# A change to a kernel

A Trainium2 kernel in raw Bass. Each change is traced through the code before it is run; then its result is given, and at the end why.

## The inputs

From the reference program:

~~~python
D_MODEL = 1024
BATCH = 1
SEQ = 512
DEPTH = 2
HEAD_DIM = 64
N_HEADS_TOTAL = D_MODEL // HEAD_DIM
N_HEADS_A = N_HEADS_TOTAL // 4
N_HEADS_B = N_HEADS_TOTAL // 4
N_HEADS_C = N_HEADS_TOTAL // 2
N_KV_C = N_HEADS_C // 4
N_IDX_HEADS = 4
IDX_DIM = HEAD_DIM
TOPK_MAX = 256
WINDOW = 128
BLOCK = 128
ROPE_THETA = 10000.0
NORM_EPS = 1e-6
MIX_WIDTH = N_HEADS_TOTAL * HEAD_DIM
D_FF = -(-8 * D_MODEL // (3 * 256)) * 256
_COLS = (N_HEADS_A * HEAD_DIM, HEAD_DIM, HEAD_DIM,
         N_IDX_HEADS * IDX_DIM, IDX_DIM, N_IDX_HEADS,
         N_HEADS_B * HEAD_DIM, N_HEADS_B * HEAD_DIM, N_HEADS_B * HEAD_DIM,
         N_HEADS_C * HEAD_DIM, N_KV_C * HEAD_DIM, N_KV_C * HEAD_DIM)
IN_COLS = sum(_COLS)
CHUNK = 64
Q_BLOCK = 128
RMS_EPS = 1e-6
SUBLN_EPS = 1e-5
D_MIX = D_MODEL
D_FF_2 = 4 * D_MODEL
DA_WIDTH = D_MIX // 4
DA_V = 64
DA_HEADS = DA_WIDTH // DA_V
DA_QK = DA_V // 2
MLA_WIDTH = D_MIX // 4
MLA_V = 64
MLA_HEADS = MLA_WIDTH // MLA_V
MLA_NOPE = 64
def setup_inputs(seed=0):
    out = dict(first_inputs(seed))
    for name, value in second_inputs(seed + 1).items():
        if name != "x":
            out[name + "_2"] = value
    return out
def setup_inputs(seed=0):
    import zlib
    import numpy as np
    out = dict(_drawn_inputs(seed))
    spreads = {}
    factors = {'ln1': 3.907,
     'ln2': 6.288,
     'qn_a': 8.0,
     'kn_a': 8.0,
     'qn_c': 8.0,
     'kn_c': 8.0,
     'sinks': 22.199,
     'g_out': 5.52,
     'norm_g_2': 16.191,
     'diff_lambda_2': 8.0,
     'diff_subln_g_2': 200.0,
     'mla_q_norm_g_2': 64.0,
     'mla_kv_norm_g_2': 60.127,
     'conv_b_2': 60.176,
     'ssm_norm_g_2': 64.0,
     'b_ada_2': 3.57,
     'a_log_2': 2.69,
     'd_skip_2': 64.0}
    for name, (base, spread) in spreads.items():
        noise = np.random.default_rng([zlib.crc32(name.encode()), seed]).standard_normal(out[name].shape)
        drawn = base * np.exp(spread * noise) if base else spread * noise
        out[name] = jnp.asarray(drawn.astype(out[name].dtype))
    for name, factor in factors.items():
        out[name] = (out[name] * factor).astype(out[name].dtype)
    return out
~~~

## The kernel

This version passes the check below. Parts that the changes do not touch are left out, as marked.

~~~python
import math
from contextlib import ExitStack
import numpy as np
import concourse.bass as bass
from concourse import mybir
F32 = mybir.dt.float32
I32 = mybir.dt.int32
ALU = mybir.AluOpType
ACT = mybir.ActivationFunctionType
AX = mybir.AxisListType
P = 128
SEQ = 512
D = 1024
DEPTH = 2
KT = D // P
QT = SEQ // P
HD = 64
# ... lines 18 to 27 left out
PIECE = 256
PIECES = 6 * D // PIECE
LAYERS = 2 * DEPTH
# ... lines 31 to 44 left out
SIDES = (slice(0, HALF), slice(HALF, SEQ))
X_DVE, X_POOL = (0, 1, 3, 4, 6), (2, 5, 7)
# ... lines 47 to 56 stand in the diff
C_N = C_MISC + 16
def constants():
    c = np.zeros((P, C_N), np.float32)
    i = np.arange(P)
    c[:, C_IDENT:C_IDENT + P] = np.eye(P)
# ... lines 62 to 70 left out
    c[:, C_STRICTNEG:C_STRICTNEG + P] = np.where(i[:, None] < i[None, :], 0, NEG)
    c[:, C_CAUSALNEG:C_CAUSALNEG + P] = np.where(i[None, :] <= i[:, None], 0, NEG)
    c[:, C_BAND:C_BAND + P] = np.where(i[None, :] > i[:, None], 0, NEG)
    c[:, C_BAND + P:C_BAND + 2 * P] = np.where(i[None, :] <= i[:, None], 0, NEG)
    for m in range(16):
        c[64 + m + 16, C_ROTM + 64 + m] = -1
        c[64 + m, C_ROTM + 64 + m + 16] = 1
    c[:, C_DELTA:C_DELTA + P] = np.eye(P)
    c[:, C_CHUNK + SEQ - P:C_CHUNK + SEQ] = np.where(i[None, :] // 64 <= i[:, None] // 64, 0, NEG)
    inv = (1.0 / (np.float32(10000.0) ** (np.arange(0, HD, 2, dtype=np.float32) / np.float32(HD)))).astype(np.float32)
    ang = np.arange(SEQ, dtype=np.float32)[None, :] * inv[i % 32][:, None]
    c[:, C_COS:C_COS + SEQ] = np.cos(ang)
# ... lines 83 to 89 stand in the diff
    for l in range(DEPTH):
        m[:, 2 + l] = 0.8 - 0.6 * np.exp(-0.3 * l)
    inv2 = (1.0 / (np.float32(10000.0) ** (np.arange(0, 32, 2, dtype=np.float32) / np.float32(32)))).astype(np.float32)
    m[64:96, 4] = inv2[np.arange(32) % 16]
    return c
class Signal:
    def __init__(self, sem, per, base=0):
        self.sem, self.per, self.base, self.seen = sem, per, base, 0
    def up(self):
        self.seen += 1
        return self.sem, 1
    def now(self):
        return self.sem, self.base + self.seen
    def after(self, l, k):
        return self.sem, l * self.per + (self.base + k)
    def check(self, times):
        assert self.seen == times * self.per, (self.sem, self.seen, self.per)
class Chain:
    def __init__(self, sem):
        self.sem, self.n = sem, 0
    def up(self):
        self.n += 1
        return self.sem, 1
    def last(self):
        return self.sem, self.n
class Banks:
    def __init__(self, full, free, base):
        self.full, self.free, self.uses = full, free, list(base)
        self.where, self.turn = {}, {}
    def add(self, job, group):
        t = self.turn.get(group, 0)
        self.turn[group] = t + 1
# ... lines 122 to 131 left out
    def ready(self, l, job):
        b, n = self.where[(l,) + job]
        return self.full[b], n + 1
    def taken(self, l, job):
        b, n = self.where[(l,) + job]
        return self.free[b], n + 1
# ... lines 138 to 150 left out
    kind, h, nh, i = group
# ... lines 152 to 221 left out
def ffn_slabs(blk):
    out = []
    for u in FFN1 if blk == 1 else FFN2:
        if slab_of(blk, u) not in out:
# ... lines 226 to 245 stand in the diff
    return o
def order1(l):
# ... lines 248 to 276 left out
    mods = []
# ... lines 278 to 304 left out
        for st in steps:
# ... lines 306 to 314 left out
def jobs1(st):
    kind = st[0]
# ... lines 317 to 330 left out
    if kind in ("sc", "idx"):
# ... lines 332 to 338 left out
    if kind in ("pss", "rope", "ot", "bot"):
        return [(st, SMALL)]
    if kind in ("mg", "mp"):
        return [(st, SIDE if st[1] < MOD_FIRST else SMALL)]
# ... lines 343 to 349 stand in the diff
V2_N = W_LAM + 128
V_LN1, V_LN2, V_QNA, V_KNA, V_QNC, V_KNC, V_SINK, V_GOUT, V1_N = 0, 8, 16, 17, 18, 19, 20, 28, 36
S_C = 0
S_BIAS = S_C + 2 * KT
S_V1 = S_BIAS + LAYERS * 6 * KT
S_V2 = S_V1 + DEPTH * V1_N
S_N = S_V2 + DEPTH * V2_N
# ... lines 357 to 371 left out
    return next(k for k, t in enumerate(TURNS2) if t >= g)
# ... lines 373 to 394 left out
def order2(l):
# ... lines 396 to 409 left out
    for h in range(10):
# ... lines 411 to 416 left out
        if 0 <= h - 2 < 8:
            scans.append([("yo", h - 2)])
# ... lines 419 to 437 left out
    o += ffn_steps(FFN2, 1, l < DEPTH - 1, sums)
    o += [(s, 1, n) for s in ("ys", "yg") for n in (KT - 2, KT - 1)] + [("post", 1)]
    return o
STEPS2 = [order2(l) for l in range(DEPTH)]
SLABS2 = ([("xbc", 0), ("bv", 0), ("cq", 0), ("z", 0), ("mix", 0), ("aqk", 0)]
          + [("wo", s) for s in range(2)] + ffn_slabs(2))
LAST2 = {("xbc", 0): ("proj", 9), ("bv", 0): ("projv", 3), ("cq", 0): ("proj", 3), ("z", 0): ("proj", 13),
         ("mix", 0): ("mv", 3), ("aqk", 0): ("proj", 17)}
# ... lines 446 to 455 left out
def jobs2(st):
    kind = st[0]
# ... lines 458 to 467 left out
    if kind in ("xd", "G"):
# ... lines 469 to 471 left out
    if kind in ("cqss", "kvss", "kr", "mqr", "dtt"):
        return [(st, OUT + SMALL)]
    if kind in ("sn", "ot"):
# ... lines 475 to 478 left out
        return [(st + (j,), TURN[j:j + 1]) for j in range(len(chunks_of(GROUPS2[st[1]])))]
# ... lines 480 to 486 stand in the diff
def pieces_behind(blk):
    out, q = {}, 0
    slabs = ffn_slabs(blk)
    for n, key in enumerate(slabs):
        out[key] = list(range(q, min(4 * n, 2 * PIECES)))
        q = min(4 * n, 2 * PIECES)
    assert q == 2 * PIECES
# ... lines 494 to 497 left out
for _l in range(DEPTH):
    for _key in ([("mod", s) for s in range(MOD_FIRST)] if _l == 0 else []) + SLABS1:
        ALL_SLABS.append((1, _l) + _key)
        if _l == 0 and _key == ("qb", 0):
            ALL_SLABS += [(1, 0, "mod", s) for s in range(MOD_FIRST, MOD_SLABS)]
for _l in range(DEPTH):
    ALL_SLABS += [(2, _l) + _key for _key in SLABS2]
class Slabs:
    def __init__(self, block, landed):
        self.landed, self.block = landed, block
        self.at = {key: (n % RING, 16 * (n // RING + 1)) for n, key in enumerate(ALL_SLABS)}
    def slot(self, l, key):
        return self.at[(self.block, l) + key][0]
    def ready(self, l, key):
        slot, count = self.at[(self.block, l) + key]
        return self.landed[slot], count
def build(nc, A, out):
    ctx = ExitStack()
    with ctx:
        def sb(name, shape, dt=F32):
            return ctx.enter_context(nc.sbuf_tensor(name, shape, dt))
        def sem(name):
            return ctx.enter_context(nc.semaphore(name))
        cst = sb("cst", [P, C_N])
# ... lines 522 to 529 left out
        sqb = sb("sqb", [P, 2, SEQ])
# ... lines 531 to 535 left out
        modN = sb("modN", [P, 6 * KT])
# ... lines 537 to 539 left out
        bias4 = small[:, S_BIAS:S_BIAS + LAYERS * 6 * KT].rearrange("p (l j) -> p l j", l=LAYERS)
        vall1 = small[:, S_V1:S_V1 + DEPTH * V1_N].rearrange("p (l j) -> p l j", l=DEPTH)
        vall2 = small[:, S_V2:S_V2 + DEPTH * V2_N].rearrange("p (l j) -> p l j", l=DEPTH)
        modT = sb("modT", [P, 6 * KT])
        c4 = sb("c4", [P, LAYERS, KT])
# ... lines 545 to 556 left out
        bank = [ctx.enter_context(nc.psum_tensor(f"bank{i}", [P, SEQ], F32)) for i in range(8)]
        stage = [sel[:, 2 * j:2 * j + 2, :].rearrange("p (k a) n -> p k (a n)", k=1).rearrange(
# ... lines 559 to 564 stand in the diff
        flat_vt = VT[:, :, :].rearrange("p a b -> p (a b)")
        turned = [quarters(flat_vt[:, 0:1024], 4), quarters(flat_vt[:, 1024:2048], 4),
# ... lines 567 to 602 left out
        ones = cst[:, C_ONES:C_ONES + P]
# ... lines 604 to 634 left out
        full = [sem(f"bank_full{i}") for i in range(8)]
        free = [sem(f"bank_free{i}") for i in range(8)]
        landed = [sem(f"slab_landed{i}") for i in range(RING)]
        held = sem("held")
        cst_in, small_in, ident_in = sem("cst_in"), sem("small_in"), sem("ident_in")
        cz_clear, cz_ready = sem("cz_clear"), sem("cz_ready")
        mod_row = sem("mod_row")
        mod_rest = sem("mod_rest")
        x_in = sem("x_in")
        out_done = sem("out_done")
        pos_ready = sem("pos_ready")
        c_exp, c_ready = sem("c_exp"), sem("c_ready")
        x_turned, out_ready = sem("x_turned"), (sem("out_ready0"), sem("out_ready1"))
        pool_order = Chain(sem("pool_order"))
        dve_order, act_order = Chain(sem("dve_order")), Chain(sem("act_order"))
        def sig(name, per, base=0):
            return Signal(sem(name), per, base)
        s1 = dict(
# ... lines 653 to 665 left out
            sx=sig("slab_sums", len(FFN1)), ud=sig("chunk_done", len(OPEN1)), ht=sig("h_turned", 16),
            gd=sig("gate_done", FT1), ut=sig("hidden_turned", FT1 // 2),
# ... lines 668 to 673 stand in the diff
        ml2 = [Signal(s, 16 * PIECES, 16 * PIECES * DEPTH) for s in mland]
        bk1 = plan_banks(STEPS1, jobs1, full, free, [1] * 8)
        sl1, sl2 = Slabs(1, landed), Slabs(2, landed)
        block = ctx.enter_context(nc.Block())
        bk2 = plan_banks(STEPS2, jobs2, full, free, bk1.uses)
# ... lines 679 to 700 left out
        pos_in = sem("pos_in")
        @block.sync
        def _(sp):
            sp.dma_start(small[:, :], A["small"]).then_inc(small_in, 16)
            sp.dma_start(cst[:, 0:2 * P], A["consts"][:, 0:2 * P]).then_inc(ident_in, 16)
# ... lines 706 to 711 left out
            for n, (blk, l, kind, s) in enumerate(ALL_SLABS):
# ... lines 713 to 717 left out
                if n == RING - 1:
                    sp.dma_start(cst[:, 2 * P:C_N], A["consts"][:, 2 * P:C_N]).then_inc(cst_in, 16)
                if blk == 1:
                    for p in BEHIND1.get((kind, s), ()):
                        if p == 0:
                            sp.wait_ge(*bk1.ready(l, ("wo", 1, 0, 0)))
                        if p >= 2:
                            sp.wait_ge(*ma1.after(l, p - 1))
                        piece(l, p)
                elif l < DEPTH - 1:
                    for p in BEHIND2.get((kind, s), ()):
                        if p == 0:
                            sp.wait_ge(*bk2.ready(l, ("wo", 1, 0, 0)))
                        if p >= 2:
                            sp.wait_ge(*ma2.after(l, p - 1))
# ... lines 733 to 739 left out
        def _(pool):
# ... lines 741 to 767 left out
            for l in range(DEPTH):
                for st in STEPS1[l]:
                    kind = st[0]
                    if kind == "pss":
# ... lines 772 to 776 left out
                        pool.wait_ge(*s1["pa"].now())
                    elif kind == "rope":
                        n = st[1]
                        pool.wait_ge(*bk1.ready(l, st))
                        pool.tensor_tensor(PT[:, n, :], PT[:, n, :], cst[:, C_COS:C_COS + SEQ], ALU.mult).then_inc(
# ... lines 782 to 798 left out
                if l == 0:
                    pool.wait_ge(mod_rest, 1)
                    pool.dma_start(posi[64:96, :], A["positions_2"].broadcast_to([32, SEQ])).then_inc(pos_in, 16)
            total = tmp[:, 0, :]
            def add_squares(l, w, n):
                c = SIDES[w] if w < 2 else slice(0, SEQ)
                pool.wait_ge(*s2["psq"].after(l, NS2 + KT * w + n + 1))
                if n > 1:
                    pool.wait_ge(*s2["sa"].now())
# ... lines 808 to 830 left out
        def _(pe):
# ... lines 832 to 838 left out
            def gemm(dst, lhs, rhs, n, ready=None):
                for k in range(n):
                    if ready:
# ... lines 842 to 852 stand in the diff
                b11, b21, b22, f1, (f2, f3, f4) = moving(blk, u)
                kp = chunk((HALF1, HALF2)[blk - 1], u)[1]
                into = [bank[bk.bank(l, product(u, j))] for j in range(4)]
# ... lines 856 to 863 left out
                pe.wait_ge(*landed_at)
                if first:
                    pe.wait_ge(*bk.before(l, product(u, 0)))
                mm = part(0, 0, a11, b11, first, last, left_at)
                if last:
                    mm.then_inc(full[bk.bank(l, product(u, 0))], 1)
                if first:
                    pe.wait_ge(*bk.before(l, product(u, 3)))
                part(3, 0, a12, b21, first, False)
                pe.wait_ge(*sums_at)
                if first:
                    pe.wait_ge(*bk.before(l, product(u, 1)))
                part(1, 0, e2, f2, first, False)
                mm = part(1, HALF, a21, f3, False, last)
                if last:
                    mm.then_inc(full[bk.bank(l, product(u, 1))], 1)
                if first:
                    pe.wait_ge(*bk.before(l, product(u, 2)))
                part(2, 0, e1, f1, first, False)
                mm = part(2, HALF, a22, f4, False, last)
                if last:
                    mm.then_inc(full[bk.bank(l, product(u, 2))], 1)
                mm = part(3, HALF, e4, b22, False, last)
                if last:
                    mm.then_inc(full[bk.bank(l, product(u, 3))], 1)
                else:
                    mm.then_inc(*s["ud"].up())
            def first_pair(blk, l, rest):
                bk, s, sl = (bk1, s1, sl1) if blk == 1 else (bk2, s2, sl2)
# ... lines 893 to 912 left out
                for n, u in enumerate(units):
                    pe.wait_ge(*bk.before(l, product(u, 1)))
                    part(n, 1, HALF, w[n][2], f3, False, lambda k: s["ht"].after(l, k + 1))
                for n, u in enumerate(units):
                    pe.wait_ge(*bk.before(l, product(u, 2)))
# ... lines 918 to 924 left out
            for l in range(DEPTH):
                for st in STEPS1[l]:
# ... lines 927 to 929 left out
                            pe.wait_ge(*bk1.before(l, job))
                    home = bk1.bank(l, st) if bk1.has(l, st) else None
# ... lines 932 to 938 stand in the diff
                        left = None
# ... lines 940 to 948 left out
                    elif kind == "mg":
# ... lines 950 to 952 left out
                        for k in range(KT):
                            r = 32 * (k % 4)
                            mm = pe.matmul(dst[r:r + 32, :], cz[:, k, :], w8[:, k, :], start=(k < 4), stop=(k >= 4),
                                           tile_position=(0, r))
                        mm.then_inc(*done)
                    elif kind == "mp":
# ... lines 959 to 963 left out
                        mm.then_inc(*done)
                    elif kind == "ns":
# ... lines 966 to 969 left out
                        mm.then_inc(*done)
# ... lines 971 to 985 left out
                    elif kind == "projv":
# ... lines 987 to 989 left out
                        gemm(dst[:, 0:V_N], lambda k: hT[:, k, P * i:P * i + P], lambda k: w8[:, k, 0:V_N],
                             KT).then_inc(*done)
                    elif kind == "pss":
                        pe.wait_ge(*s1["psq"].after(l, normed_at[st[1]] + 1))
                        pe.matmul(dst[:, :], bd64, sqb[:, normed_at[st[1]] % 2, :], start=True,
                                  stop=True).then_inc(*done)
                    elif kind == "rope":
# ... lines 997 to 1001 left out
                        pe.matmul(dst[:, :], cst[:, C_ROT64:C_ROT64 + P], PT[:, n, :], start=True,
                                  stop=True).then_inc(*done)
# ... lines 1004 to 1034 left out
                    elif kind == "bpv":
# ... lines 1036 to 1043 left out
                        mm.then_inc(*done)
                    elif kind == "bot":
# ... lines 1046 to 1049 left out
                        mm.then_inc(*done)
                    elif kind == "sc":
# ... lines 1052 to 1057 left out
                        for h in range(h0, h0 + nh):
                            p = slice(HD * (h % 2), HD * (h % 2) + HD)
                            b = bk1.bank(l, st + (("even", "odd")[h % 2],))
                            at = n * ((h - h0) // 2)
# ... lines 1062 to 1077 left out
                    elif kind == "pv":
# ... lines 1079 to 1090 left out
                        mm.then_inc(*done)
                    elif kind == "ot":
# ... lines 1093 to 1096 left out
                        mm.then_inc(*done)
                    elif kind == "wo":
# ... lines 1099 to 1108 left out
                        gemm(dst[:, c], lambda k: w4[:, k, P * n:P * n + P],
                             lambda k: (OC if s == 0 else hT)[:, k, c], 4).then_inc(*done)
            for l in range(DEPTH):
                for st in STEPS2[l]:
# ... lines 1113 to 1115 left out
                            pe.wait_ge(*bk2.before(l, job))
                    home = bk2.bank(l, st) if bk2.has(l, st) else None
# ... lines 1118 to 1124 stand in the diff
                        left = None
                        if u[0] == "dn" and u[2] == 0:
# ... lines 1127 to 1134 left out
                    elif kind == "ns":
                        c, q = (SIDES[st[2]], KT * (1 + st[2])) if st[1] else (slice(0, SEQ), 0)
                        for k in range(KT):
                            pe.wait_ge(*s2["sq"].after(l, q + k + 1))
                            mm = pe.matmul(dst[:, c], ones, hT[:, k, c], start=(k == 0), stop=(k == KT - 1))
                        mm.then_inc(*done)
                    elif kind in ("pj", "proj"):
# ... lines 1142 to 1148 left out
                        if n == 3:
                            pe.sem_inc(held, 1)
                            gemm(dst[64:96, :], lambda k: w[:, k, c:c + 32], lambda k: hT[:, k, :],
                                 KT).then_inc(*done)
# ... lines 1153 to 1162 left out
                    elif kind == "projv":
# ... lines 1164 to 1166 left out
                        gemm(dst[:, 0:264], lambda k: hT[:, k, P * i:P * i + P], lambda k: w8[:, k, 0:264],
                             KT).then_inc(*done)
                    elif kind in ("cqss", "kvss", "sn"):
                        q = [n for n, (job, _) in enumerate(SUMS2) if job == st]
                        for k in q:
                            pe.wait_ge(*s2["psq"].after(l, k + 1))
                            mm = pe.matmul(dst[:, :], ones, sqb[:, k % 2, :], start=(k == q[0]), stop=(k == q[-1]))
                            mm.then_inc(*(done if k == q[-1] else s2["sqr"].up()))
                    elif kind in ("kr", "mqr"):
# ... lines 1176 to 1178 left out
                        pe.matmul(dst[64:96, :], cst[64:96, C_ROTM + 64:C_ROTM + 96], U[64:96, t, :], start=True,
                                  stop=True).then_inc(*done)
                    elif kind in ("mq", "mk", "mv"):
                        base = ring[:, sl2.slot(l, ("mix", 0)), :]
                        pe.wait_ge(*sl2.ready(l, ("mix", 0)))
                        if kind == "mq":
# ... lines 1185 to 1187 left out
                            gemm(dst[0:96, :], lambda k: w[:, k, 96 * h:96 * h + 96], lambda k: U[:, CQ + k, :],
                                 2).then_inc(*done)
                        elif kind == "mk":
                            h = st[1]
                            pe.wait_ge(*s2["hn"].after(l, 3))
                            pe.matmul(dst[0:64, :], base[:, 768 + P * h:768 + P * h + 64], U[:, CKV, :],
                                      start=True, stop=True).then_inc(*done)
                        else:
# ... lines 1196 to 1198 left out
                            pe.matmul(dst[:, 0:256].rearrange("p (h c) -> p h c", h=4),
                                      U[:, CKV, P * i:P * i + P], v, start=True, stop=True).then_inc(*done)
                    elif kind == "dtt":
# ... lines 1202 to 1204 left out
                        mm.then_inc(*done)
                    elif kind == "sc":
# ... lines 1207 to 1210 left out
                        if c == "m":
                            pe.wait_ge(*s2["mr"].after(l, 5))
                            pe.wait_ge(*bk2.taken(l, ("mk", 3)))
                            for hh in range(nh):
                                b = banks[hh % 2]
                                at = n * (hh // 2)
# ... lines 1217 to 1247 left out
                    elif kind == "pv":
# ... lines 1249 to 1260 left out
                        mm.then_inc(*done)
                    elif kind == "ot":
# ... lines 1263 to 1267 left out
                        mm.then_inc(*done)
                    elif kind == "xd":
# ... lines 1270 to 1272 left out
                        mm.then_inc(*done)
                    elif kind == "G":
                        _, g, s = st
                        p = slice(64 * g, 64 * g + 64)
                        pe.matmul(dst[:, P * s:SEQ], U[p, BC, P * s:P * s + P], U[p, CC, P * s:SEQ], start=True,
                                  stop=True).then_inc(*done)
                    elif kind == "da":
# ... lines 1280 to 1284 left out
                        pe.matmul(dst[:, :], cst[0:8, C_SELH + P * h:C_SELH + P * h + P], dtf[:, :], start=True,
                                  stop=True).then_inc(*done)
                    elif kind == "y":
# ... lines 1288 to 1293 left out
                        mm.then_inc(*done)
                    elif kind == "wo":
# ... lines 1296 to 1306 left out
                        gemm(dst[:, c], lambda k: w4[:, k, P * n:P * n + P], lambda k: right[k][:, c], 4).then_inc(*done)
                    elif kind == "post":
                        w, c = (2, slice(0, SEQ)) if st[1] else (st[2], SIDES[st[2]])
                        pe.wait_ge(*s2["sa"].after(l, (KT - 1) * (w + 1)))
                        pe.matmul(dst[:, c], ones, tmp[:, 0, c], start=True, stop=True).then_inc(*done)
            for half in range(2):
                for t in range(4):
                    pe.wait_ge(*x_ready(DEPTH - 1, 4 * half + t))
                for i in range(QT):
                    b = 2 * i + half
                    pe.wait_ge(free[b], final[b])
# ... lines 1318 to 1321 left out
        def _(act):
            def first_product(bk, sets, l, u):
                n = sets.index(u[:3])
                act.wait_ge(*bk.ready(l, product(u, 0)))
                if n >= 2:
                    act.wait_ge(*bk.taken(l, ("p",) + sets[n - 2] + (3,)))
                b = bk.bank(l, product(u, 0))
                act.activation(first[n % 2], bank[b][:, 0:HALF], ACT.Copy).then_inc(free[b], 1)
# ... lines 1330 to 1333 left out
            for l in range(DEPTH):
                act.preload_act_table_set("natural_log_exp_and_others")
                act.sem_clear(act_order.sem)
                act_order.n = 0
                for st in STEPS1[l]:
# ... lines 1339 to 1359 left out
                    elif kind == "nh":
# ... lines 1361 to 1366 left out
                        for n, k in enumerate(ORDER[w]):
                            act.wait_ge(*s1["xn"].after(l, q + n + 1))
                            act.activation(hT[:, k, c], hT[:, k, c], ACT.Identity,
                                           bias=modT[:, 24 * w + k:24 * w + k + 1],
# ... lines 1371 to 1392 left out
                    elif kind == "pss":
# ... lines 1394 to 1398 left out
                        act.activation(nw[:, k % 2, :], src[:, :], ACT.Identity,
                                       bias=cst[:, C_MISC + 5:C_MISC + 6], scale=-0.5 / HD).then_inc(
# ... lines 1401 to 1438 left out
                    elif kind == "bpv":
# ... lines 1440 to 1445 left out
                        at = sqb[:, h // 2, :].rearrange("p (j d) -> p j d", j=4)[:, :, HD * (h % 2):HD * (h % 2) + HD]
# ... lines 1447 to 1526 left out
            for l in range(DEPTH):
                act.preload_act_table_set("natural_log_exp_and_others")
                act.sem_clear(act_order.sem)
                act_order.n = 0
                def squares(q, src):
# ... lines 1532 to 1543 left out
                    act.activation(sqb[:, q % 2, c], src, ACT.Square).then_inc(*s2["psq"].up())
                def root(job, r, scale, e, done, c=slice(0, SEQ)):
                    act.wait_ge(*bk2.ready(l, job))
                    b = bk2.bank(l, job)
                    act.activation(rb[:, r, c], bank[b][:, c], ACT.Ln, bias=e, scale=scale).then_inc(free[b], 1)
                    act.wait_ge(*bk2.taken(l, job))
                    act.activation(rb[:, r, c], rb[:, r, c], ACT.Exp, scale=-0.5).then_inc(*done)
                for st in STEPS2[l]:
# ... lines 1552 to 1559 left out
                    elif kind == "nq":
                        for k in range(KT):
                            act.wait_ge(*(x_ready(l - 1, k) if l else s1["xd"].after(DEPTH - 1, k // 2 + 1)))
# ... lines 1563 to 1570 left out
                    elif kind == "nh":
# ... lines 1572 to 1575 left out
                        for n, k in enumerate(ORDER[w]):
                            act.wait_ge(*s2["xn"].after(l, q + n + 1))
                            act.activation(hT[:, k, c], hT[:, k, c], ACT.Identity,
                                           bias=modT[:, 24 * w + k:24 * w + k + 1],
# ... lines 1580 to 1603 left out
                    elif kind == "dt":
# ... lines 1605 to 1607 left out
                        act.activation(dtu[:, :, :], dtu[:, :, :], ACT.Ln, bias=ones[:, 0:1]).then_inc(
# ... lines 1609 to 1636 left out
                    elif kind == "tp":
# ... lines 1638 to 1640 left out
                        for part, (a, z) in enumerate(chunks_of(GROUPS2[g])):
                            job = st + (part,)
                            act.wait_ge(*bk2.ready(l, job))
                            act.activation(rowT[g % 2][:, P * a:P * z], bank[bk2.bank(l, job)][:, 0:P * (z - a)],
                                           ACT.Copy).then_inc(free[bk2.bank(l, job)], 1)
# ... lines 1646 to 1706 left out
                    elif kind == "ys":
                        w, n = st[1:3]
                        if w == 0:
                            s = st[3]
                            act.wait_ge(*s2["wd"].after(l, KT * s + n + 1))
# ... lines 1712 to 1717 stand in the diff
                        act.wait_ge(*s2["psq"].after(l, NS2 + 2 * KT + n + 1))
                        act.activation(y_tile(n), y_tile(n), ACT.Copy, scale=modG[:, 1, n:n + 1]).then_inc(*s2["yg"].up())
# ... lines 1720 to 1737 left out
        def _(dve):
            def link(ins):
                ins.then_inc(*dve_order.up())
                dve.wait_ge(*dve_order.last())
            for t in range(KT):
                dve.wait_ge(full[t], 1)
                dve.tensor_copy(xT[:, t, :], bank[t][:, :]).then_inc(free[t], 1)
            dve.wait_ge(c_exp, 1)
            link(dve.tensor_scalar(csc[:, :, :], csc[:, :, :], 1.0, None, ALU.add))
# ... lines 1747 to 1756 stand in the diff
                    if j == 0:
                        ins = dve.tensor_scalar(a, w[:, k, :], c[:, j:j + 1], None, ALU.mult)
                    else:
                        ins = dve.scalar_tensor_tensor(a, w[:, k, :], c[:, j:j + 1], a, ALU.mult, ALU.add)
                    if k < KT // 2 - 1:
# ... lines 1762 to 1767 stand in the diff
                link(dve.tensor_tensor(b12, b12, b11, ALU.subtract))
                link(dve.tensor_tensor(t[0], b22, b12, ALU.subtract))
                dve.tensor_tensor(t[2], b21, t[0], ALU.subtract).then_inc(*ready)
            def turn_first(l, s):
                lo, hi = hT[:, 0:4, :], hT[:, 4:8, :]
                t, ht = turned, s["ht"]
# ... lines 1774 to 1786 left out
            def recombine(bk, l, u, left=None, right=None):
                b = [bank[bk.bank(l, product(u, j))] for j in range(4)]
                f = [free[bk.bank(l, product(u, j))] for j in range(4)]
                dve.wait_ge(*bk.taken(l, product(u, 0)))
                dve.wait_ge(*bk.ready(l, product(u, 1)))
                link(dve.tensor_tensor(sum2, b[1][:, 0:HALF], first[set_turn(bk, u)], ALU.add))
                dve.tensor_tensor(sum3, b[1][:, HALF:SEQ], sum2, ALU.add).then_inc(f[1], 1)
                dve.wait_ge(*bk.taken(l, product(u, 1)))
                dve.wait_ge(*bk.ready(l, product(u, 2)))
# ... lines 1796 to 1799 left out
                dve.wait_ge(*bk.taken(l, product(u, 2)))
                dve.wait_ge(*bk.ready(l, product(u, 3)))
                low, high = (sum2, sum4) if left is None else (left[:, 0:HALF], left[:, HALF:SEQ])
# ... lines 1803 to 1809 stand in the diff
            dve.tensor_copy(cz[:, :, 0:1], c4[:, 0, :].unsqueeze(2)).then_inc(cz_ready, 1)
            dve.wait_ge(cst_in, 16)
# ... lines 1812 to 1815 left out
            for l in range(DEPTH):
                dve.sem_clear(dve_order.sem)
# ... lines 1818 to 1822 left out
                for st in STEPS1[l]:
# ... lines 1824 to 1826 left out
                    freed = (free[home], 1) if home is not None else None
                    if kind == "mp":
                        sl = st[1]
                        dve.wait_ge(*bk1.ready(l, st))
                        dve.tensor_tensor(modT[:, 4 * sl:4 * sl + 4], src[:, 0:4], bias4[:, 0, 4 * sl:4 * sl + 4],
# ... lines 1832 to 1842 left out
                    elif kind == "prep":
                        link(dve.tensor_copy(modT[:, :], modN[:, :]))
# ... lines 1845 to 1848 left out
                                link(ins)
                        ins.then_inc(*s1["mod"].up())
# ... lines 1851 to 1867 stand in the diff
                    elif kind == "tn":
                        turn_first(l, s1)
                    elif kind == "angles":
                        dve.wait_ge(pos_in, 16)
                        rows = slice(64, 96)
                        pf, turns, ang = sqb[rows, 0, :], sqb[rows, 1, :], yB[rows, 0, :]
                        link(dve.tensor_copy(pf, posi[rows, :]))
                        link(dve.tensor_scalar(ang, pf, cst[rows, C_MISC + 4:C_MISC + 5], None, ALU.mult))
# ... lines 1876 to 1888 left out
                    elif kind == "unit" and closes(st[1:]):
# ... lines 1890 to 1899 left out
                        else:
# ... lines 1901 to 1906 left out
                            if u[1] == 1:
                                ins.then_inc(*s1["xd"].up())
                                dve.wait_ge(*s1["xd"].now())
# ... lines 1910 to 1927 left out
                    elif kind == "rope":
# ... lines 1929 to 1932 left out
                        dve.tensor_tensor(tmp[:, 0, :], src[:, :], cst[:, C_SIN:C_SIN + SEQ], ALU.mult).then_inc(
# ... lines 1934 to 1979 left out
                    elif kind == "br":
                        _, h, s = st
                        for kt in ((0, 1) if s == 0 else (2,)):
# ... lines 1983 to 1987 left out
                            dve.tensor_tensor(z, z, bank[b][:, 0:n], ALU.subtract).then_inc(free[b], 1)
# ... lines 1989 to 1999 left out
                    elif kind == "bon":
# ... lines 2001 to 2004 left out
                        at = sqb[:, h // 2, :].rearrange("p (j d) -> p j d", j=4)[:, :, HD * (h % 2):HD * (h % 2) + HD]
                        dve.tensor_tensor(at, at, sb_[:, 4:8].unsqueeze(2).broadcast_to([P, 4, HD]), ALU.mult).then_inc(
                            *s1["bn"].up())
                    elif kind == "sc":
# ... lines 2009 to 2019 left out
                        for hh in range(nh):
                            job = st + (("even", "odd")[hh % 2],)
                            b = bk1.bank(l, job)
                            at = n * (hh // 2)
# ... lines 2024 to 2027 left out
                            if hh >= nh - 2:
                                ins.then_inc(free[b], 1)
# ... lines 2030 to 2050 left out
                    elif kind == "on":
# ... lines 2052 to 2057 left out
                        dve.tensor_tensor(o, o, stat[:, 24:24 + nh].unsqueeze(2).broadcast_to([P, nh, HD]),
# ... lines 2059 to 2068 left out
            for l in range(DEPTH):
                dve.sem_clear(dve_order.sem)
                dve_order.n = 0
                link(dve.tensor_copy(vec[:, :], vall2[:, l, :]))
                for st in STEPS2[l]:
                    kind = st[0]
                    home = bk2.bank(l, st) if bk2.has(l, st) else None
                    src = bank[home] if home is not None else None
                    freed = (free[home], 1) if home is not None else None
# ... lines 2078 to 2094 stand in the diff
                        turn(U[:, i, :], U[:, j, :], [hidden_turned(n, t)[:, i, :] for t in range(3)], s2["ut"].up())
                    elif kind == "tn":
                        turn_first(l, s2)
                    elif kind == "unit" and closes(st[1:]):
# ... lines 2099 to 2104 left out
                        else:
# ... lines 2106 to 2109 left out
                            dve.wait_ge(*s2["yd"].now())
                    elif kind == "prep":
                        link(dve.tensor_copy(modT[:, :], modN[:, :]))
# ... lines 2113 to 2121 left out
                        for w in range(2):
# ... lines 2123 to 2125 left out
                            dve.tensor_reduce(sm[:, w:w + 1], sm[:, 16:48], AX.X, ALU.add).then_inc(
# ... lines 2127 to 2190 left out
                    elif kind == "sc":
# ... lines 2192 to 2199 left out
                        if c == "m":
                            for hh in range(nh):
                                job = st + (("even", "odd")[hh % 2],)
                                b = bk2.bank(l, job)
                                at = n * (hh // 2)
# ... lines 2205 to 2209 left out
                                if hh >= nh - 2:
                                    ins.then_inc(free[b], 1)
                        else:
                            for half in range(2):
# ... lines 2214 to 2220 left out
                                ins.then_inc(free[b], 1)
# ... lines 2222 to 2259 left out
                    elif kind == "on":
# ... lines 2261 to 2270 left out
                        dve.tensor_tensor(o, o, r.unsqueeze(2).broadcast_to([P, nh, HD]), ALU.mult).then_inc(*s2["un"].up())
# ... lines 2272 to 2305 left out
                    elif kind == "yo":
# ... lines 2307 to 2310 left out
                        dve.scalar_tensor_tensor(U[p, XC + h // 2, :], U[p, XC + h // 2, :],
                                                 vec[p, W_DSK + h // 2:W_DSK + h // 2 + 1], bank[b][p, :],
                                                 ALU.mult, ALU.add).then_inc(free[b], 1)
# ... lines 2314 to 2425 left out
    for n, (blk, l, kind, s) in enumerate(ALL_SLABS):
# ... lines 2427 to 2438 left out
~~~

## The check

Each version is built for the chip and then run in the instruction-level simulator with its race detector on. The run must end, and the outputs must be finite and agree with the reference within bounds. A version can fail by a data race, a semaphore race, a deadlock, NaN or inf, wrong values, a read of memory that it has not written, or a refusal by the build. The simulator fills memory that was never written with NaN and refuses most reads of bytes that still belong to an earlier tile.

## Change 1, to the kernel above

~~~diff
--- before.py
+++ after.py
@@ -47,10 +47,11 @@
 ORDER = ((0, 1, 2, 3, 4, 5, 6, 7), (0, 4, 1, 5, 2, 6, 3, 7))
 C_IDENT, C_ONES, C_BD64, C_ROT64, C_TRI, C_STRICT, C_STRICTNEG, C_CAUSALNEG = (P * i for i in range(8))
 C_BAND = 8 * P
-C_ROTM = 10 * P
+C_FOLD = 10 * P
 C_COS = 11 * P
 C_SIN = C_COS + SEQ
 C_SELH = C_SIN + SEQ
+C_ROTM = C_SELH
 C_DELTA = C_SELH + 8 * P
 C_CHUNK = C_DELTA + SEQ
 C_MISC = C_CHUNK + SEQ
@@ -83,7 +84,9 @@
     c[:, C_SIN:C_SIN + SEQ] = np.sin(ang)
     for h in range(8):
         c[h, C_SELH + h * P:C_SELH + (h + 1) * P] = 1
+    c[:, C_FOLD:C_FOLD + P] = (i[:, None] % 32) == (i[None, :] % 32)
     m = c[:, C_MISC:]
+    m[:, 8:12] = (i[:, None] // 32) == np.arange(4)[None, :]
     m[:, 0] = EPS
     m[:, 1] = SUB_EPS
     m[:, 5] = -0.5 * EPS
@@ -226,20 +229,19 @@
             out.append(slab_of(blk, u))
     return out
 def ffn_steps(units, wide, mods, after):
-    o, turn, at = [], 0, {}
+    o, turn, at = [], 0, None
     for t, u in enumerate(units):
-        if mods and 0 <= t - 3 < PIECES:
-            o.append(("mb", t - 3, at[t - 3]))
+        if mods and t == PIECES + 2:
+            o.append(("mb", at))
         o.append(("unit",) + u)
         turn += closes(u)
         if t + 2 < len(units):
             o.append(("S",) + units[t + 2])
-        if mods:
-            if 0 <= t - 1 < PIECES:
-                o += [("ma", 2 * t - 2), ("ma", 2 * t - 1)]
-            if 0 <= t - 2 < PIECES:
-                at[t - 2] = 4 * ((turn + 1) % 2)
-                o.append(("mm", t - 2, at[t - 2]))
+        if mods and 0 <= t - 1 < PIECES:
+            o += [("ma", 2 * t - 2), ("ma", 2 * t - 1), ("mt", t - 1)]
+        if mods and t == PIECES + 1:
+            at = 4 * ((turn + 1) % 2)
+            o.append(("mm", at))
         if u[0] == "gu" and u[2] == wide - 1:
             o.append(("turn", u[1]))
         o += after(t)
@@ -343,7 +345,7 @@
     if kind == "ns":
         return [(st, SIDE[1:3] if st[1:] == (1, 1) else SIDE)]
     if kind == "mm":
-        return [(st, (st[2],))]
+        return [(st, (st[1],))]
     return []
 W_NG, W_SUBLN, W_QN, W_KVN, W_CW, W_CB, W_DSK, W_SNG, W_DTB, W_ALOG, W_LI, W_LAM = (
     0, 32, 33, 35, 36, 60, 66, 70, 74, 82, 90, 91)
@@ -480,7 +482,7 @@
     if kind == "pv":
         return [(st, OUT)]
     if kind == "mm":
-        return [(st, (st[2],))]
+        return [(st, (st[1],))]
     if kind in ("ns", "post"):
         return [(st, SIDE[1:3] if st == ("ns", 1, 1) else SIDE)]
     return []
@@ -559,6 +561,7 @@
             "p o (k n) -> p (o k) n", k=KT // 2) for j in range(2)]
         acc = [nw[:, 0, 0:PIECE], nw[:, 0, PIECE:2 * PIECE]]
         first = [nw[:, 1, 0:HALF], nw[:, 1, HALF:SEQ]]
+        mod_turned, mod_sums = sqb[:, 0, 0:PIECE], sqb[:, 1, 0:8 * PIECES]
         sum2, sum4, sum3, sumx = rb[:, 0, 0:HALF], rb[:, 0, HALF:SEQ], rb[:, 1, 0:HALF], rb[:, 1, HALF:SEQ]
         def quarters(t, k):
             return t.rearrange("p (k n) -> p k n", k=k)
@@ -668,6 +671,10 @@
             xd=sig("x_updated", NQ),
         )
         macc = sem("mod_summed")
+        folded = sem("mod_folded")
+        mt1, mt2 = Signal(folded, 1), Signal(folded, 1, DEPTH)
+        taken = sem("mod_taken")
+        mu1, mu2 = Signal(taken, 1), Signal(taken, 1, DEPTH)
         mland = [sem("mod_landed0"), sem("mod_landed1")]
         ma1, ma2 = Signal(macc, 2 * PIECES), Signal(macc, 2 * PIECES, 2 * PIECES * DEPTH)
         ml1 = [Signal(s, 16 * PIECES) for s in mland]
@@ -842,11 +849,9 @@
                         pe.wait_ge(*ready(k))
                     mm = pe.matmul(dst, lhs(k), rhs(k), start=(k == 0), stop=(k == n - 1))
                 return mm
-            def mod_product(p, summed, dst):
-                pe.wait_ge(*summed)
-                for j in range(2):
-                    mm = pe.matmul(dst[:, j:j + 1], acc[p % 2][:, P * j:P * j + P], ones[:, 0:1], start=True, stop=True)
-                return mm
+            def mod_product(folded_at, dst):
+                pe.wait_ge(*folded_at)
+                return pe.matmul(dst[:, 0:8 * PIECES], cst[:, C_FOLD:C_FOLD + P], mod_sums, start=True, stop=True)
             def strassen(blk, l, u, n, landed_at, sums_at, left_at):
                 bk, s = (bk1, s1) if blk == 1 else (bk2, s2)
                 a11, a12, a21, a22, (e1, e2, e4) = weights(blk, l, u, n)
@@ -932,7 +937,7 @@
                     dst = bank[home] if home is not None else None
                     done = (full[home], 1) if home is not None else None
                     if kind == "mm":
-                        mod_product(st[1], ma1.after(l, 2 * st[1] + 2), dst).then_inc(*done)
+                        mod_product(mt1.after(l, 1), dst).then_inc(*done)
                     elif kind == "unit":
                         u = st[1:]
                         n = FFN1.index(u)
@@ -1118,7 +1123,7 @@
                     dst = bank[home] if home is not None else None
                     done = (full[home], 1) if home is not None else None
                     if kind == "mm":
-                        mod_product(st[1], ma2.after(l, 2 * st[1] + 2), dst).then_inc(*done)
+                        mod_product(mt2.after(l, 1), dst).then_inc(*done)
                     elif kind == "unit":
                         u = st[1:]
                         n = FFN2.index(u)
@@ -1712,6 +1717,8 @@
                             squares(NS2 + KT * s + n, U[:, Y0[n], SIDES[s]])
                         else:
                             act.wait_ge(*s2["yd"].after(l, n // 2 + 1))
+                            if n == 0 and l < DEPTH - 1:
+                                act.wait_ge(*mu2.after(l, 1))
                             squares(NS2 + 2 * KT + n, y_tile(n))
                     elif kind == "yg":
                         n = st[2]
@@ -1747,10 +1754,8 @@
             link(dve.reciprocal(csc[:, :, :], csc[:, :, :]))
             for l in range(LAYERS):
                 link(dve.tensor_tensor(c4[:, l, :], cT[:, l // DEPTH, :], csc[:, l // DEPTH, :], ALU.mult))
-            def mod_sum(q, landed_at, read_at, c, done_at):
+            def mod_sum(q, landed_at, c, done_at):
                 dve.wait_ge(*landed_at)
-                if read_at:
-                    dve.wait_ge(*read_at)
                 a, w = acc[(q // 2) % 2], stage[q % 2]
                 for k in range(KT // 2):
                     j = KT // 2 * (q % 2) + k
@@ -1762,6 +1767,24 @@
                         link(ins)
                 ins.then_inc(macc, 1)
                 dve.wait_ge(*done_at)
+            def mod_fold(p, done):
+                link(dve.transpose(mod_turned, acc[p % 2]))
+                ins = dve.tensor_reduce(mod_sums[:, 8 * p:8 * p + 8], mod_turned.rearrange("p (b i) -> p b i", i=32), AX.X,
+                                        ALU.add)
+                if p == PIECES - 1:
+                    ins.then_inc(*done.up())
+                else:
+                    link(ins)
+            def mod_take(bk, l, st, bias, done):
+                job, turned = ("mm", st[1]), sqb[:, 0, 0:8 * PIECES].rearrange("p (j q) -> p j q", q=4)
+                dve.wait_ge(*bk.ready(l, job))
+                dve.tensor_tensor(turned, bank[st[1]][:, 0:8 * PIECES].rearrange("p (j q) -> p j q", q=4),
+                                  cst[:, C_MISC + 8:C_MISC + 12].unsqueeze(1).broadcast_to([P, 2 * PIECES, 4]),
+                                  ALU.mult).then_inc(free[st[1]], 1)
+                dve.wait_ge(*bk.taken(l, job))
+                link(dve.tensor_reduce(modN[:, :], turned, AX.X, ALU.add))
+                dve.tensor_tensor(modN[:, :], modN[:, :], bias, ALU.add).then_inc(*done.up())
+                dve.wait_ge(*done.now())
             def turn(lo, hi, t, ready):
                 b11, b12, b21, b22 = lo[:, 0:HALF], lo[:, HALF:SEQ], hi[:, 0:HALF], hi[:, HALF:SEQ]
                 link(dve.tensor_tensor(t[1], b22, b12, ALU.subtract))
@@ -1803,7 +1826,6 @@
                 dve.tensor_tensor(high, b[3][:, HALF:SEQ], sum4, ALU.add).then_inc(*dve_order.up())
                 dve.tensor_tensor(low, b[3][:, 0:HALF], first[set_turn(bk, u)], ALU.add).then_inc(f[3], 1)
                 dve.wait_ge(*bk.taken(l, product(u, 3)))
-            mm_of = {}
             def set_turn(bk, u):
                 return (SETS1 if bk is bk1 else SETS2).index(u[:3]) % 2
             dve.wait_ge(cz_clear, 1)
@@ -1851,17 +1873,11 @@
                     elif kind == "ma":
                         q = st[1]
                         p = q // 2
-                        mod_sum(q, ml1[q % 2].after(l, 16 * (p + 1)), bk1.ready(l, mm_of[p - 2]) if p >= 2 else None,
-                                c4[:, l + 1, :], ma1.after(l, q + 1))
-                    elif kind == "mm":
-                        mm_of[st[1]] = st
+                        mod_sum(q, ml1[q % 2].after(l, 16 * (p + 1)), c4[:, l + 1, :], ma1.after(l, q + 1))
+                    elif kind == "mt":
+                        mod_fold(st[1], mt1)
                     elif kind == "mb":
-                        job = mm_of[st[1]]
-                        c = 2 * st[1]
-                        dve.wait_ge(*bk1.ready(l, job))
-                        dve.tensor_tensor(modN[:, c:c + 2], bank[st[2]][:, 0:2], bias4[:, l + 1, c:c + 2],
-                                          ALU.add).then_inc(free[st[2]], 1)
-                        dve.wait_ge(*bk1.taken(l, job))
+                        mod_take(bk1, l, st, bias4[:, l + 1, :], mu1)
                     elif kind == "turn":
                         i, j, n = hidden(1, st)
                         turn(U[:, i, :], U[:, j, :], [hidden_turned(n, t)[:, i, :] for t in range(3)], s1["ut"].up())
@@ -2078,17 +2094,11 @@
                     if kind == "ma":
                         q = st[1]
                         p = q // 2
-                        mod_sum(q, ml2[q % 2].after(l, 16 * (p + 1)), bk2.ready(l, mm_of[p - 2]) if p >= 2 else None,
-                                c4[:, LAYERS - 1, :], ma2.after(l, q + 1))
-                    elif kind == "mm":
-                        mm_of[st[1]] = st
+                        mod_sum(q, ml2[q % 2].after(l, 16 * (p + 1)), c4[:, LAYERS - 1, :], ma2.after(l, q + 1))
+                    elif kind == "mt":
+                        mod_fold(st[1], mt2)
                     elif kind == "mb":
-                        job = mm_of[st[1]]
-                        c = 2 * st[1]
-                        dve.wait_ge(*bk2.ready(l, job))
-                        dve.tensor_tensor(modN[:, c:c + 2], bank[st[2]][:, 0:2], bias4[:, LAYERS - 1, c:c + 2],
-                                          ALU.add).then_inc(free[st[2]], 1)
-                        dve.wait_ge(*bk2.taken(l, job))
+                        mod_take(bk2, l, st, bias4[:, LAYERS - 1, :], mu2)
                     elif kind == "turn":
                         i, j, n = hidden(2, st)
                         dve.wait_ge(*s2["ua"].after(l, 2 * st[1] + 2))
~~~

### Trace

**Step 1. The hunks in order.**
- Offsets: `C_FOLD` takes column 10P, and `C_ROTM` now equals `C_SELH`. `C_N` keeps its size.
- `constants()`: adds a 128x128 matrix of `i % 32` equality, and a 4-column mask in misc columns 8:12.
- `ffn_steps`: one `mm` and one `mb` per FFN, and an `mt` after each pair of `ma`.
- `jobs1`, `jobs2`: the bank of `mm` is now `st[1]`.
- `build`: `mod_turned` is `sqb[:, 0, 0:256]` and `mod_sums` is `sqb[:, 1, 0:192]`.
- Semaphores `folded` and `taken`, with `mt1`, `mt2`, `mu1`, `mu2`.
- PE: `mod_product` becomes one matmul of 192 columns.
- ACT: `ys` waits `mu2` at n == 0.
- DVE: `mod_sum` loses `read_at`; `mod_fold` and `mod_take` are new; `mm_of` goes.

**Step 2. Do the constants collide?** `C_SELH` is written only on rows 0 to 7, by `c[h, C_SELH + h * P:...] = 1`. The rotation writes rows 64 to 95, columns +64 to +95. The readers are `cst[0:8, C_SELH + P * h:...]` and `cst[64:96, C_ROTM + 64:C_ROTM + 96]`. Rows are disjoint, so neither reader sees the other's numbers. `C_BAND` spans 8P to 10P and `C_COS` starts at 11P, so `C_FOLD` has its own 128 columns. Misc columns 0 to 5 are used by the printed writes, and 8:12 fits within 16. `C_FOLD` and the mask lie beyond 2P, inside the `cst_in` load. DVE waits `cst_in` before its layer loop, and PE reaches `mm` only after the full DVE chain of the last piece, through `folded`.

**Step 3. Does the arithmetic give the old result?** `PIECES` is 6*1024/256 = 24. Formerly `modN[m, 2p+j]` was the sum over 128 partitions of acc column 128j+m. The Trainium skill says that the Vector transpose works on independent 32x32 blocks, so `mod_turned[32a+i, 32b+r] = acc[32a+r, 32b+i]`.

The reduce over the innermost 32 gives `mod_sums[32a+i, 8p+b]`, the sum over partition group a of column 32b+i. The fold matmul adds the four groups a, so output row m, column 8p+b holds the total of acc column 32b + m%32.

The wanted column 128j+m is 32(4j + m//32) + m%32, hence b = 4j + m//32. The bank column is 4(2p+j) + m//32, which is what `(j q)` with q=4 and the mask `i // 32 == q` select. For p=0, j=1, m=70: b = 6, column 6, remainder 6, acc column 198 = 128+70. For p=12, j=0, m=33: bank column 97, q=1, acc column 33. For p=23, j=1, m=127: bank column 191, acc column 255. All three agree. The other three products are multiplied by 0 and are finite.

**Step 4. Operand shapes and legality.** The PE moving operand is [128,192] in SBUF, and its output of 192 fp32 fits one bank. `mod_take` reads one PSUM tensor and one broadcast SBUF tensor, both [128,48,4]. Its reduce yields [128,48], equal to `modN` and to `bias4[:, l+1, :]`. The transpose is SBUF to SBUF with both sides multiples of 32; its fp32 width is not addressed by the Trainium skill. The reduce of [128,8,32] gives 8 columns, and 24 calls fill 0 to 191, so PE reads nothing unwritten.

**Step 5. Step order and bank life.** At t=1, `ma 0`, `ma 1`, `mt 0`. At t=12, `ma 22`, `ma 23`, `mt 11`. At t=24, `ma 46`, `ma 47`, `mt 23`. At t=25, `mm`; at the head of t=26, `mb`. The old list issued its last `mm` at t=25 and last `mb` at t=26, with the same bank formula, so the length needed is unchanged. `mm` opens and `mb` frees with no unit between them. The job is unique per layer: `("mm", at)` is formed the same way in `mod_take`. `free[st[1]]` rises once per use.

**Step 6. Semaphore values.** `folded` rises once per mods layer: block 1 waits 1 and 2, block 2 layer 0 waits 2+0+1 = 3. `taken` follows the same values, and `mu2.now()` is 3, equal to `mu2.after(0, 1)`. Block 2 layer 1 has no mods, and the ACT wait is guarded by `l < DEPTH - 1`. The clears touch only `dve_order` and `act_order`.

**Step 7. DVE neighbours.** Is removing `read_at` safe? Outside `mod_sum`, `acc[p % 2]` is now read only by the transpose, which is inside `link`. `mod_sum` ends with `dve.wait_ge(*done_at)`, so the transpose reads finished sums. For p < 23 the reduce is linked before the next transpose. For p=23 it increments `folded` without a wait; the next writer of those bytes is `mod_take`, whose `bk.ready` follows PE's wait on `folded`. Inside `mod_take`, `bk.taken` orders multiply and reduce, `link` orders reduce and add, and `done.now()` closes the add before `prep` copies `modN`.

**Step 8. Who else uses sqb?** In block 1 the printed users are `pss`, `bpv`, `bon`, PE's reads and `angles`. The attention uses come before the last `wo` steps, whose results DVE has awaited before the FFN; matmuls complete in order. The next layer's squares depend on `hT`, scaled through `modT`, which `prep` writes after `mb`.

`angles` writes `sqb[rows, 0, :]` and `sqb[rows, 1, :]` on rows 64 to 95. Were it placed between two `mt` steps, earlier `mod_sums` columns would be overwritten. Its place in `order1` is left out. The gate arithmetic of FFN1 on ACT is left out too. Both stay open.

**Step 9. Block 2.** The final `ys` writes `sqb[:, q % 2]` on ACT, beside DVE's and PE's use. The wait at n == 0 on `mu2` comes before both halves are written, as n=1 follows in ACT order. `mu2` follows the last read of `mod_turned`, and through `bk.ready` the PE read of `mod_sums`. Pool's reads for the earlier `post` are ordered by PE's wait on `sa`, then through the x update.

Could the wait hang? `mb` needs `mm` at t=25, which needs units up to 25. `ys` n=0 needs `yd` from a closed second-half `dn` set, and these sets are the last of the list; n = 6 and 7 come after the loop. The unit lists are left out. If n=0 stands at the end of t=25 or later, ACT has already served everything `mb` needs. Only an earlier place would close a cycle, and the lateness of the second-half sets speaks against it.

**Step 10. Weighing.** The algebra, bank life and counts close. The riskiest new access is the reuse of `sqb`; in block 2 it is closed by `act.wait_ge(*mu2.after(l, 1))`. What remains is the unseen place of `angles` and unseen FFN1 temporaries, which would give wrong values or a race, and the unseen place of `ys`, which could hang. No printed line leads to a failure, so the forecast is a pass.

Verdict before the run: it passes the check (chance of passing: 77 in 100).

### Result

The version passed the check. It also gave the right result on a Trainium2 chip.

## Why change 1 passed

A near version failed with a data race:

~~~text
RaceCondition: Single-core race (core 0)
WRITE(sqb) without proper synchronization with prior op READ(sqb) which is DVE instruction #2977, but this WRITE is only synchronized with DVE instructions through #2976.
Prior Instruction I-21287 : DVE TensorReduce wait:S[bank_free0]>=124 out=[dt.float32@modN_set:[[48, 128], [1, 48]]] in=[dt.float32@sqb_set:[[1024, 128], [4, 48], [1, 4]]] op=AluOpType.add axis=AxisListType.X  update:S[dve_order]++1
Current Instruction I-14164 : ACT Activation wait:S[bank_full7]>=143 out=[dt.float32@sqb_set:[[1024, 128], [1, 512]]] in=[dt.float32@U_set+14848:[[16384, 128], [1, 512]], 0, 1, 0] func=ActivationFunctionType.Square  update:S[squares_2]++1
~~~

From that version to this one (the hunks that bear on the fault; 2 others are left out):

~~~diff
--- before.py
+++ after.py
@@ -675,4 +674,6 @@
         folded = sem("mod_folded")
         mt1, mt2 = Signal(folded, 1), Signal(folded, 1, DEPTH)
+        taken = sem("mod_taken")
+        mu1, mu2 = Signal(taken, 1), Signal(taken, 1, DEPTH)
         mland = [sem("mod_landed0"), sem("mod_landed1")]
         ma1, ma2 = Signal(macc, 2 * PIECES), Signal(macc, 2 * PIECES, 2 * PIECES * DEPTH)
@@ -1718,5 +1719,5 @@
                             act.wait_ge(*s2["yd"].after(l, n // 2 + 1))
                             if n == 0 and l < DEPTH - 1:
-                                act.wait_ge(*bk2.taken(l, ("mm", MOD_BANK2)))
+                                act.wait_ge(*mu2.after(l, 1))
                             squares(NS2 + 2 * KT + n, y_tile(n))
                     elif kind == "yg":
@@ -1775,5 +1776,5 @@
                 else:
                     link(ins)
-            def mod_take(bk, l, st, bias):
+            def mod_take(bk, l, st, bias, done):
                 job, turned = ("mm", st[1]), sqb[:, 0, 0:8 * PIECES].rearrange("p (j q) -> p j q", q=4)
                 dve.wait_ge(*bk.ready(l, job))
@@ -1783,5 +1784,6 @@
                 dve.wait_ge(*bk.taken(l, job))
                 link(dve.tensor_reduce(modN[:, :], turned, AX.X, ALU.add))
-                link(dve.tensor_tensor(modN[:, :], modN[:, :], bias, ALU.add))
+                dve.tensor_tensor(modN[:, :], modN[:, :], bias, ALU.add).then_inc(*done.up())
+                dve.wait_ge(*done.now())
             def turn(lo, hi, t, ready):
                 b11, b12, b21, b22 = lo[:, 0:HALF], lo[:, HALF:SEQ], hi[:, 0:HALF], hi[:, HALF:SEQ]
@@ -2097,5 +2099,5 @@
                         mod_fold(st[1], mt2)
                     elif kind == "mb":
-                        mod_take(bk2, l, st, bias4[:, LAYERS - 1, :])
+                        mod_take(bk2, l, st, bias4[:, LAYERS - 1, :], mu2)
                     elif kind == "turn":
                         i, j, n = hidden(2, st)
~~~

The fragile spot is the reuse of `sqb`. In `mod_take` the multiply writes its product into `sqb[:, 0, 0:8 * PIECES]` and raises `free[st[1]]`, and only afterwards does the reduce read those bytes. ACT's last `squares` write the same half of `sqb`.

The near version made ACT wait on `bk2.taken(l, ("mm", MOD_BANK2))`, which the multiply meets. Its message names a TensorReduce into `modN`, DVE #2977, that reads `sqb` as [4, 48], [1, 4], and an ACT Square that writes `sqb` at offset 0. That write is synchronized only through #2976, likely the multiply, so it could land under the reduce's read.

This version keeps the multiply's increment of the bank's free count and gives ACT a later one, on the new semaphore `taken`. The reduce is inside `link`, as before, so DVE waits for it. The bias add then carries `.then_inc(*done.up())`, and ACT waits with `act.wait_ge(*mu2.after(l, 1))`, value 3 for layer 0. Meeting that wait implies that the reduce has finished. It also implies that PE's read of `mod_sums` has finished, because `mod_take` begins with `bk.ready`.

The deciding rule comes from the code and the message: a bank's free count proves that the bank was read, not that the SBUF copy made from it was. The chip run also gave the right result.

The trace in hindsight. The forecast was right. Steps 7 and 9 decided it: `link` closes the reduce, and `mu2` follows "the last read of `mod_turned`" and the reduce of `turned`, which is the read named in the near message. Recounted: 24 pieces, bank columns 6, 97 and 191, and waits of 1, 2 and 3. 

Step 8 left `angles` and the FFN1 temporaries open, and step 9 left the place of `ys` open; both rested on left-out lines. Step 9's ordering of Pool's reads and step 8's ordering of the next layer's squares were partly assumed. The pass settles in the simulator that none of these races or hangs. The chip's right result supports the fp32 transpose that step 4 left open.

To carry over. When a change parks an intermediate in a shared SBUF buffer, check that the next writer on another engine waits for an increment that proves the last read of that buffer finished, and not for the release of the PSUM bank from which it was filled.
